# A change to a kernel

A Trainium2 kernel in Tile. Each change is traced through the code before it is run; then its result is given, and at the end why.

## The inputs

From the reference program:

~~~python
D_MODEL = 1024
BATCH = 1
SEQ = 1024
DEPTH = 1
HEAD_DIM = 64
ROPE_THETA = 10000.0
EPS = 1e-6
ATTN_SCALE = HEAD_DIM ** -0.5
Q_BLOCK = 128
DSA_HEADS = 8
DSA_Q_RANK = 256
DSA_KV_RANK = 128
IDX_HEADS = 8
IDX_DIM = 64
IDX_SCALE = IDX_HEADS ** -0.5 * IDX_DIM ** -0.5
DSA_TOPK_MAX = 256
NSA_HEADS = 8
NSA_KV_HEADS = 2
NSA_GROUP = NSA_HEADS // NSA_KV_HEADS
CMP_BLOCK = 32
CMP_STRIDE = 16
SLC_BLOCK = 64
SLC_COUNT = 16
WINDOW = 512
FORCE_BONUS = 1e4
MIX_WIDTH = DSA_HEADS * HEAD_DIM + NSA_HEADS * HEAD_DIM
IN_SIZES = (DSA_Q_RANK, DSA_KV_RANK, IDX_DIM, IDX_HEADS,
            NSA_HEADS * HEAD_DIM, 3 * 2 * NSA_KV_HEADS * HEAD_DIM, NSA_HEADS * 3)
IN_WIDTH = sum(IN_SIZES)
MEM_LEN = 256
XATTN_HEADS = 4
XATTN_HEAD_DIM = 128
D_FF = 4 * D_MODEL
kernel_name = "hybrid_dsa_nsa_memory_block"
~~~

The reference program's inputs, by name, type and shape:

~~~text
x: float32 [1, 1024, 1024]
mem: float32 [1, 256, 1024]
norm1_g: float32 [1, 1024]
w_in: float32 [1, 1024, 1760]
dsa_cq_g: float32 [1, 256]
dsa_ckv_g: float32 [1, 128]
w_dsa_uq: float32 [1, 256, 512]
w_dsa_ukv: float32 [1, 128, 128]
w_idx_q: float32 [1, 256, 512]
idx_k_ln_g: float32 [1, 64]
idx_k_ln_b: float32 [1, 64]
dsa_qn_g: float32 [1, 64]
dsa_kn_g: float32 [1, 64]
nsa_cmp_pe: float32 [1, 2, 32, 64]
w_nsa_cmp: float32 [1, 2, 32, 64, 64]
nsa_qn_g: float32 [1, 64]
nsa_kn_g: float32 [1, 3, 64]
w_out: float32 [1, 1024, 1024]
norm2_g: float32 [1, 1024]
mem_norm_g: float32 [1, 1024]
w_xq: float32 [1, 1024, 512]
w_xk: float32 [1, 1024, 512]
w_xv: float32 [1, 1024, 512]
xq_norm_g: float32 [1, 128]
xk_norm_g: float32 [1, 128]
w_xo: float32 [1, 512, 1024]
norm3_g: float32 [1, 1024]
w_ff_in: float32 [1, 1024, 4096]
w_ff_out: float32 [1, 4096, 1024]
~~~

## The kernel

This version passes the check below. Parts that the changes do not touch are left out, as marked.

~~~python
import math
from contextlib import ExitStack, contextmanager
import numpy as np
import concourse.bass as bass
import concourse.tile as tile
from concourse import mybir
# ... lines 7 to 12 stand in the diff
U16 = mybir.dt.uint16
AF = mybir.ActivationFunctionType
ALU = mybir.AluOpType
AX = mybir.AxisListType
BF = mybir.dt.np(BF16)
PSUM = bass.MemoryType.PSUM
DRAM = bass.MemoryType.DRAM
P = 128
L = 1024
DM = 1024
NT = L // P
PARTS = ((0, 4), (4, 4))
# ... lines 25 to 30 left out
KG = 2
NS = 4
G = 3
RINGS = {
    "p1": {"x4": 4, "st": 2, "relu": 4, "wraw": 4, "whi": 6, "wlo": 6, "c8": 4, "c4": 2, "kraw": 5},
    "p2": {"x4": 3, "relu": 3, "wlo": 4, "c8": 3, "c4": 1, "kraw": 4},
    "dn": {"b4": 4, "h": 12, "relu": 4, "wraw": 2, "whi": 4, "wlo": 4},
    "res": {"b4": 4, "g": 2},
    "d2": {"b4": 4, "xo": 2, "h": 8, "relu": 4, "wraw": 6, "whi": 8, "wlo": 8},
    "d4": {"w": 2, "hh": 10, "hl": 10},
    "d3": {"h": 12, "relu": 2, "wraw": 3, "whi": 9, "wlo": 9},
}
PSUMS = {"p1": {"D": 4, "M": 3, "C": 1}, "main": {"S": 2, "PT": 2, "PV": 1, "D": 2, "M": 1}}
TAGS = {"p1": ("D", "M", "C"), "p2": ("D", "M", "D"), "dn": ("D", "M"), "d2": ("S", "PT"), "d3": ("D", "M")}
PLAN_HEAD = ("ag", "av")
PLAN_MAIN = ("ag",)
# ... lines 47 to 52 stand in the diff
    half = 32
    inv = (10000.0 ** (-(np.arange(half, dtype=np.float32) / np.float32(half)).astype(np.float64))).astype(np.float32)
    ang = (np.arange(L, dtype=np.float32)[:, None] * inv[None, :]).astype(np.float64)
    cos, sin = np.cos(ang).astype(np.float32), np.sin(ang).astype(np.float32)
    c2 = np.concatenate([cos, cos], 1)
    s2 = np.concatenate([-sin, sin], 1)
    end = np.minimum(np.arange(64) * 16 + 31, L - 1)
    i = np.arange(P)
    masks = np.zeros((P, 640), np.float32)
    masks[:, :128] = np.where(i[None, :] > i[:, None], 0.0, BIG)
    masks[:, 512:] = np.where(i[None, :] <= i[:, None], 0.0, BIG)
    tt = np.arange(L).reshape(NT, P)
    n = np.arange(64)
    cm = np.where((n[None, None, :] * 16 + 31 <= tt[:, :, None]) & (n < NCMP), 0.0, BIG).astype(np.float32)
    return {
        "c_ident": np.eye(P, dtype=np.float32),
        "c_trig": np.ascontiguousarray(np.concatenate([cos, s2], 1).reshape(NT, P, 96).transpose(1, 0, 2)),
        "c_ctab": np.tile(np.stack([c2[end], s2[end]], 1), (2, 1, 1)),
# ... lines 71 to 77 stand in the diff
        "dsa_qn_g", "nsa_qn_g", "nsa_kn_g0", "xq_norm_g")
def laid_out(a):
    x = {f"x_T{t}": a["x"][0].reshape(NT, P, DM // P, P)[t].transpose(2, 1, 0) for t in range(NT)}
    g = {"norm1_gT": a["norm1_g"].reshape(DM // P, P).T}
    w = a["w_in"].reshape(DM // 2 // P, 2, P, -1).transpose(0, 2, 1, 3)
    ins = {f"w_in{c}": np.concatenate([w[..., o:o + n] for o, n in parts], -1) for c, parts in W_IN_CHUNKS.items()}
    ws = {}
    for name in TILED:
        m = a[name].reshape(a[name].shape[-2:])
        k, n = m.shape
        ws[name] = m.reshape(k // 2 // P, 2, P, n // 256, 256).transpose(3, 0, 2, 1, 4)
    c = a["w_nsa_cmp"].reshape(2, 2, 8, 2, 64, 64).transpose(0, 3, 4, 2, 1, 5)
    pe = a["nsa_cmp_pe"].reshape(2, 32, 64).transpose(2, 0, 1)
    kn = a["nsa_kn_g"].reshape(3, 64)
    flat = {**{n: a[n].reshape(-1) for n in ROWS if n in a}, **{f"nsa_kn_g{i}": kn[i] for i in range(3)}}
    return {**x, **g, **ins, **ws, "w_cmp": c.reshape(2, P, 8, 2, 64), "pe_T": np.concatenate([pe, pe], 0),
            "rows": np.concatenate([flat[n] for n in ROWS])[None]}
TC_ARGS = {"schedule_with_timeline_sim": True}
PACES = (1.5, 1.35, 1.35, 1.75, 1.75)
REST = 70.0
def drain(gen):
    for _ in gen:
# ... lines 100 to 125 left out
def together(att, fill, projected, first):
    da = df = lead = 0.0
    tile_, need, part, pace = -1, -2, 0, PACES[0]
    la = lf = True
    while la:
        held = part > len(projected)
# ... lines 132 to 173 left out
def build(nc, tc, I, C, out):
    v, s, g, te = nc.vector, nc.scalar, nc.gpsimd, nc.tensor
    ctx = ExitStack()
    W = {n: I[n][0] for n in I}
    cst = ctx.enter_context(tc.tile_pool(name="cst", bufs=1))
    dr = ctx.enter_context(tc.tile_pool(name="dr", bufs=1, space=DRAM))
    psum = {"pool": None, "n": None}
    at_pool = tc.tile_pool(name="at", bufs=1, side="right", reuse_waits="tile")
    at = at_pool.__enter__()
    sp_pool = tc.tile_pool(name="sp", bufs=1, side="right", reuse_waits="tile")
    srow = sp_pool.__enter__()
    pre_pool = tc.tile_pool(name="pre", bufs=1, reuse_waits="tile")
    pre = pre_pool.__enter__()
    p1_pool, p1_psum = tc.tile_pool(name="p1", bufs=1, reuse_waits="tile"), tc.tile_pool(name="ps1", bufs=1, space=PSUM)
    p1 = p1_pool.__enter__()
    psum.update(pool=p1_psum.__enter__(), n=PSUMS["p1"])
    def pst(tag, shape):
        return psum["pool"].tile(shape, F32, tag=tag, name="ps" + tag, bufs=psum["n"][tag],
                                 padded_shape=[P, 512 // int(np.prod(shape[2:]))] + list(shape[2:]))
    def ring(pool, tag, shape, dt=F32):
        n = RINGS[pool.name if isinstance(pool.name, str) else "dn"][tag]
        return pool.tile(shape, dt, tag=tag, name=tag, bufs=n)
    def row(ap):
        return ap[None, :]
    def const(name, shape, pool=cst):
# ... lines 199 to 213 left out
    def mm(o, a, b, start, stop):
        te.matmul(o, a, b, start=start, stop=stop)
    def small(pool, tag, w, dt=F32, bufs=2, p=P):
        return pool.tile([p, w], dt, tag=tag, name=tag, bufs=bufs)
    late = {}
    gains = {"norm1_g": at.tile([P, DM // P], F32, tag="g1", name="g1")}
    nc.scalar.dma_start(gains["norm1_g"], C["norm1_gT"])
    ident = cst.tile([P, P], F32, tag="c_ident", name="c_ident")
    r1 = at.tile([P, NT], F32, tag="r1", name="r1")
    consts = cst.tile([P, 2], F32, tag="consts", name="consts")
    mhalf, ones = consts[:, 0:1], consts[:, 1:2]
# ... lines 225 to 227 left out
    def rsqrt_of(pool, ss, n, w, tag):
        ms = small(pool, tag + "ms", w)
# ... lines 230 to 233 left out
    def split_ps(src, hi, lo, by=None):
        if by is None:
            late["round"] = s.activation(hi, src, AF.Copy).ins
            late["split"] = v.tensor_tensor(lo, src, hi, op=ALU.subtract).ins
        else:
            s.activation(hi, src, AF.Identity, scale=by)
            v.scalar_tensor_tensor(lo, src, by, hi, op0=ALU.mult, op1=ALU.subtract)
    def factor(pool, x_t, junk, r):
# ... lines 242 to 244 left out
        ss = pst("M", [P, 1])
        mm(ss, part_, ones, True, True)
        ms = small(pool, "nms", 1)
        v.tensor_scalar(ms, ss, 1.0 / DM, EPS, op0=ALU.mult, op1=ALU.add)
        g.tensor_tensor(r, ms, mhalf, op=ALU.pow)
# ... lines 250 to 255 left out
    def split_w(raw, hi, lo, by=None, gain=None):
# ... lines 257 to 273 left out
        raw = ring(pool, "wraw", shape)
        for dst, src in srcs:
# ... lines 276 to 290 left out
    def load_split(pool, chunk, h):
        where = ORDER[chunk][h]
        got = []
        for k in (2 * h, 2 * h + 1):
            srcs = made[chunk, k]
            if where == 0:
                both = pre.tile([P, 2, KG, 256], F32R, tag="w", name="w", bufs=2)
                ws = [both[:, a] for a in range(2)]
            elif where == 1:
                ws = [pre.tile(list(src.shape), F32R, tag="w1", name="w1", bufs=4) for src in srcs]
            else:
                ws = [ring(pool, "wlo", list(src.shape), F32R) for src in srcs]
# ... lines 303 to 313 left out
        for dst, src in srcs:
# ... lines 315 to 322 left out
    def to_T(pool, x_t, xs, nk, tags=None):
# ... lines 324 to 336 left out
    def norm_T2(pool, x_t, gb, xs, tags=None):
        ss = small(pool, "nss", 1)
        s.activation(xs[0], x_t.rearrange("p (k c) -> p k c", c=P), AF.Square, accum_out=ss)
        r = rsqrt_of(pool, ss, DM, 1, "n")
        for c in range(0, DM, 512):
            xn = ring(pool, "relu", [P, 512])
            v.scalar_tensor_tensor(xn, x_t[:, c:c + 512], r[:, 0:1], gb[c // 512], op0=ALU.mult, op1=ALU.mult)
            to_T(pool, xn, [x[:, c // P:c // P + 4] for x in xs], 4, tags)
    def tile_of(wsrc, k0, kn, parts, chunk=None):
        if chunk is not None:
            return C[f"{wsrc}{chunk}"][k0 // KG]
# ... lines 348 to 350 left out
        return wsrc[k0 * P:(k0 + kn) * P, c0:c0 + n].rearrange("(k p) n -> p k n", p=P)
    LAST_FIRST = (4, 5, 6, 7, 0, 1, 2, 3)
    def weights(pool, xs, nk, wsrc, parts, chunk=None, ks=None, gain=None):
        w = sum(n for _, n in parts)
        if chunk is not None and (chunk, 0) in made:
            for h in range(nk // KG // 2):
                yield from load_split(pool, chunk, h)
            return
        for k0 in (ks or range(nk))[::KG]:
            kn = min(KG, nk - k0)
            srcs = [(lambda r: r, tile_of(wsrc, k0, kn, parts, chunk))]
            by = None if gain is None else gain[:, k0:k0 + kn]
# ... lines 363 to 368 stand in the diff
        for ci, parts in enumerate(chunks):
            w = sum(n for _, n in parts)
            gr = begun[ci] if begun and ci < len(begun) else list(
                weights(pool, xs, nk, wsrc, parts, None if keep is None else keep + ci, ks, gain))
            for t in range(nt):
                pt = pst(TAGS[pool.name][0], [P, w])
                for i, k in enumerate(ks or range(nk)):
                    if len(xs) == 1:
                        mm(pt, xs[0](t, k), gr[i][0], i == 0, i == nk - 1)
                        continue
                    wh, wl = gr[i]
                    xh, xl = xs[0](t, k), xs[1](t, k)
                    mm(pt, xh, wh, i == 0, False)
                    mm(pt, xh, wl, False, False)
                    mm(pt, xl, wh, False, i == nk - 1)
                consume(ci, t, pt)
                yield nk * (5 - len(xs)) * w / 2400.0
    def row_by_row(pool, xs, nk, nt, wsrc, chunks, consume):
        gs = [list(weights(pool, xs, nk, wsrc, parts)) for parts in chunks]
        for t in range(nt):
            for ci, (parts, gr) in enumerate(zip(chunks, gs)):
                yield from gemm(pool, [lambda _, k, x=x, t=t: x(t, k) for x in xs], nk, 1, wsrc, [parts],
                                lambda c, u, pt, ci=ci, t=t: consume(ci, t, pt), [gr])
    def xT(pool, nt, whole=False):
# ... lines 393 to 396 left out
    def gain(pool, src, tag="x4"):
# ... lines 398 to 411 left out
    ahead = {}
    def load_x(t):
        ahead[t] = small(srow, "S", L, bufs=NS).rearrange("p (k c) -> p k c", c=P)
        return nc.sync.dma_start(ahead[t], C[f"x_T{t}"])
    def norm_ahead(pool):
# ... lines 417 to 422 left out
        for t in range(4, 8):
            ss, ms = small(pool, "nss", 1), small(pool, "nms", 1)
# ... lines 425 to 441 left out
    def project(pool, part, late, st):
        t0, nt = PARTS[part]
        whole = part > 0
        _, xf, xt_of = late.pop("x1") if whole else xT(pre, nt)
        begun = late["first"] if whole else []
        if not whole:
# ... lines 448 to 450 left out
            ws = w_in_of(4)
# ... lines 452 to 468 left out
        ckv = [ring(pool, "c4", [P, nt, P], F32 if whole else F32R) for _ in xf[part:]]
        kraw = [ring(pool, "kraw", [P, 6, 64]) for t in range(nt)]
        KT = []
        sm = late["small"]
        cqg, ckvg, ctab = sm[:, 0:256], sm[:, 256:384], sm[:, 832:960].rearrange("p (a d) -> p a d", d=64)
        kg = sm[:, 384:832].rearrange("p (h d) -> p h d", d=64)
        lnb = kg[:, 6, :]
        qst = []
        def stage_q(k, c, t, pt):
            if t == 0:
                qst[:] = [ring(pool, "x4" if whole else "c8" if k == 0 else "st", [P, nt, 256])]
            if k != 1 and t % 2 == part:
                late["evicted"] = v.tensor_copy(qst[0][:, t, :], pt).ins
            elif k == 1:
                s.activation(qst[0][:, t, :], pt, AF.Identity, scale=r1[:, t0 + t:t0 + t + 1])
            else:
# ... lines 485 to 490 stand in the diff
            if ci in (0, 1):
                w = 256 if ci == 0 else 128
                gn = cqg if ci == 0 else ckvg
                ss = small(pool, "css", 1)
                raw = ring(pool, "relu", [P, 2, 256])
                s.activation(raw[:, 1, :w], pt[:, :w], AF.Square, scale=r_t, accum_out=ss)
                s.activation(raw[:, 0, :w], pt[:, :w], AF.Identity, scale=r_t)
                r = rsqrt_of(pool, ss, w, 1, "c")
                v.scalar_tensor_tensor(raw[:, 1, :w], raw[:, 0, :w], r[:, 0:1], gn, op0=ALU.mult, op1=ALU.mult)
                dst = [c[:, t, :, :] for c in cq] if ci == 0 else [c[:, t:t + 1, :] for c in ckv]
                to_T(pool, raw[:, 1, :], dst, w // P)
            if ci == 1:
                mu = small(pool, "mu", 1)
                v.tensor_reduce(mu, pt[:, 128:192], axis=AX.X, op=ALU.add)
                v.tensor_scalar(mu, mu, -1.0 / 64, None, op0=ALU.mult)
                v.tensor_scalar(kraw[t][:, IDX, :], pt[:, 128:192], mu[:, 0:1], r_t, op0=ALU.add, op1=ALU.mult)
# ... lines 507 to 513 stand in the diff
            if ci == 4:
                kd = ring(pool, "relu", [P, 4, 2, 64])
                s.activation(kd, pt.rearrange("p (a d) -> p a d", d=64)[:, :, None, :].to_broadcast([P, 4, 2, 64]), AF.Identity,
                             scale=r_t)
                p2 = pst("M", [P, 4, P])
                for a in range(4):
                    te.transpose(p2[:, a, :], kd[:, a, :, :].rearrange("p b d -> p (b d)"), ident)
                for kv in range(2):
# ... lines 522 to 539 stand in the diff
                kr = kraw[t]
                ta = ring(pool, "relu", [P, 6, 64])
                s.activation(ta, kr, AF.Square)
                ss = small(pool, "kss", 6)
                v.tensor_reduce(ss, ta, axis=AX.X, op=ALU.add)
                r = rsqrt_of(pool, ss, 64, 6, "k")
                v.tensor_tensor(kr, kr, r[:, :, None].to_broadcast([P, 6, 64]), op=ALU.mult)
                g.tensor_tensor(kr, kr, kg[:, 0:6, :], op=ALU.mult)
                g.tensor_tensor(kr[:, IDX, :], kr[:, IDX, :], lnb, op=ALU.add)
                tb = ring(pool, "relu", [P, 6, 64])
                g.tensor_tensor(halves(ta), halves(kr), cos[:, T, None, None, :].to_broadcast([P, 6, 2, 32]), op=ALU.mult)
                v.tensor_tensor(halves(tb), swap(kr), halves(sin[:, T, :])[:, None, :, :].to_broadcast([P, 6, 2, 32]),
                                op=ALU.mult)
                kd = ring(pool, "x4", [P, 6, 2, 64])
                v.tensor_tensor(kd, ta[:, :, None, :].to_broadcast([P, 6, 2, 64]),
                                tb[:, :, None, :].to_broadcast([P, 6, 2, 64]), op=ALU.add)
                for h0, hn in ((0, 4), (4, 2)):
                    p2 = pst("M", [P, hn, P])
                    for h in range(hn):
                        te.transpose(p2[:, h, :], kd[:, h0 + h, :, :].rearrange("p b d -> p (b d)"), ident)
                    dst = st["K"][:, h0:h0 + hn, CF + T * P:CF + (T + 1) * P]
                    s.activation(dst, p2, AF.Copy)
# ... lines 562 to 567 left out
        for kv in range(0 if part else 2):
            p3 = pe[:, kv, :].rearrange("p (a l) -> p a l", a=2)
            g.tensor_copy(KT[kv][0:64, :, nt * P:], p3[0:64])
            g.tensor_copy(KT[kv][64:128, :, nt * P:nt * P + 15], p3[64:128, :, 1:])
        first = w_in([[(968, 256)]], 4, begun)
# ... lines 573 to 576 left out
        if whole:
            wkv = [[pool.tile([P, P], F32, tag="wkv", name="wkv")]]
            nc.sync.dma_start(wkv[0][0], W["w_dsa_ukv"][:, 0:P])
        else:
            wkv = list(weights(pool, ckv, 1, W["w_dsa_ukv"], [(0, P)]))
# ... lines 582 to 601 left out
    def compress(pool, part, KT, pe, st, ctab):
        t0, nt = PARTS[part]
        m0, nm = t0 * 8, nt * 8
        for kv in range(2):
# ... lines 606 to 622 left out
            dst = cT[:, :, m0 + skip - 1:m0 + nm - 1]
            v.tensor_tensor(dst, dst, c1[:, :, skip:], op=ALU.add)
            p2 = pst("M", [P, P])
            if kv == 0:
                te.transpose(p2[:, 0:64], cT.rearrange("p a n -> p (a n)"), ident[0:64, 0:64])
                ta = ring(pool, "relu", [P, 6, 64])
                ss = small(pool, "kcss", 1)
                s.activation(ta[:, 0, :], p2[:, 0:64], AF.Copy)
                s.activation(ta[:, 1, :], p2[:, 0:64], AF.Square, accum_out=ss)
                r = rsqrt_of(pool, ss, 64, 1, "kc")
                v.tensor_tensor(ta[:, 1, :], ta[:, 0, :], ctab[:, 0, :], op=ALU.mult)
                v.tensor_tensor(halves(ta[:, 2, :]), swap(ta[:, 0, :]), halves(ctab[:, 1, :]), op=ALU.mult)
                v.tensor_tensor(ta[:, 1, :], ta[:, 1, :], ta[:, 2, :], op=ALU.add)
                kcd = ta[:, 4:6, :]
                v.tensor_scalar(kcd, ta[:, 1:2, :].to_broadcast([P, 2, 64]), r[:, 0:1], None, op0=ALU.mult)
                p3 = pst("M", [P, 2, 64])
                te.transpose(p3.rearrange("p a n -> p (a n)"), kcd.rearrange("p a n -> p (a n)"), ident)
                h0 = CMP_WITH[part]
                Kc = st["K"][:, h0:h0 + 2, 0:CF]
                s.activation(Kc, p3, AF.Copy)
                v.tensor_tensor(Kc[64:128], p3[64:128], Kc[64:128], op=ALU.subtract)
            else:
                Vc = st["Vc"][part] = at.tile([P, 2, 2, 64], F32R, tag="Vc", name="Vc", bufs=len(PARTS))
                c2 = ring(pool, "relu", [P, 2, 2, 64])[0:64]
# ... lines 647 to 653 stand in the diff
    def q_rows(aw, t, kind, hg):
        part = part_of(t)
        if aw is None:
            q = late["q"]
            room = small(srow, "S", L, bufs=NS)
            ta, tb = [room[:, c:c + 256].rearrange("p (h d) -> p h d", d=64) for c in (0, 256)]
            qd = room[:, 512:].rearrange("p (h b d) -> p h b d", h=4, b=2)
            tab = pre.tile([P, 2, 64], F32, tag="qt", name="qt")
        else:
            q = small(aw, "qin", 256).rearrange("p (h d) -> p h d", d=64)
            nc.sync.dma_start(q, qraw[kind][part][hg][:, t - PARTS[part][0], :].rearrange("p (h d) -> p h d", d=64))
            ta = small(aw, "qta", 256, bufs=1).rearrange("p (h d) -> p h d", d=64)
            tb = small(aw, "qtb", 256, bufs=1).rearrange("p (h d) -> p h d", d=64)
            qd = small(aw, "qd", 512, bufs=1).rearrange("p (h b d) -> p h b d", h=4, b=2)
            tab = None if kind == 2 else small(aw, "qtab", 128, bufs=1).rearrange("p (a d) -> p a d", d=64)
        if kind == 2:
            A, B = cos[:, t, None, None, :].to_broadcast([P, 4, 2, 32]), sin[:, t, :]
        else:
            g.tensor_tensor(halves(tab[:, 0, :]), halves(qg[:, kind, :]), cos[:, t, None, :].to_broadcast([P, 2, 32]), op=ALU.mult)
            g.tensor_tensor(tab[:, 1, :], sin[:, t, :], qgs[:, kind, :], op=ALU.mult)
            A, B = halves(tab[:, 0, :])[:, None, :, :].to_broadcast([P, 4, 2, 32]), tab[:, 1, :]
            s.activation(ta, q, AF.Square)
            ss, r = [small(aw or pre, n, 4) for n in ("qss", "qr")]
# ... lines 677 to 685 left out
    def q_prep(aw, t, kind, hg):
        qd = late.pop("qd") if "qd" in late else q_rows(aw, t, kind, hg)
        own = ("iqh", "iql", 1) if kind == 2 else ("qh", "ql", 2)
        qh = aw.tile([P, 4, P], F32R, tag=own[0], name=own[0], bufs=own[2])
        ql = aw.tile([P, 4, P], F32R, tag=own[1], name=own[1], bufs=own[2])
        p2 = pst("PT", [P, 4, P])
# ... lines 692 to 695 left out
    def chunks_of(n, ahead=False):
# ... lines 697 to 702 left out
    def index_mask(aw, st, t):
        Wd = (t + 1) * P
        acc = small(aw, "isc", L, bufs=1)
        for hg in range(2):
            qh, ql = q_prep(aw, t, 2, hg)
            for h in range(4):
                for c, n in chunks_of(t + 1):
# ... lines 710 to 715 left out
                    dst = acc[:, c * P:(c + n) * P]
# ... lines 717 to 722 left out
        sc = acc[:, :Wd]
        v.tensor_tensor(acc[:, t * P:Wd], acc[:, t * P:Wd], causal[:, 384:512], op=ALU.subtract)
        bits = sc.bitcast(I16).rearrange("p (n b) -> p n b", b=2)
        mask = small(aw, "dmask", L, BF16)[:, :Wd]
# ... lines 727 to 736 left out
        for half, src in enumerate((hi, lo)):
            c, nd = th[:, half:half + 1], need[:, half:half + 1]
            if half == 1:
                v.tensor_scalar(low, th[:, 0:1], -1.0, None, op0=ALU.mult)
                v.tensor_scalar(mask, hi, low, None, op0=ALU.is_gt, op1=ALU.add, accum_out=cnt)
                v.tensor_scalar(nd, cnt, 2.0, Wd - 2 * TOPK + 1.0, op0=ALU.mult, op1=ALU.add)
                v.scalar_tensor_tensor(lo, hi, low, lo, op0=ALU.is_equal, op1=ALU.mult)
            for b in range(15, -1, -1):
                s.activation(mask, src, AF.Sign, bias=c, accum_out=over)
                s.activation(step, over, AF.Sign, bias=nd)
                s.activation(c, step, AF.Identity, scale=-0.5 * (1 << b), bias=c)
                yield 0.1
        last = small(aw, "tkm", 1)
        v.tensor_scalar(last, th[:, 1:2], -1.0, None, op0=ALU.mult)
        v.tensor_scalar(mask, hi, low, None, op0=ALU.is_gt)
        v.scalar_tensor_tensor(mask, lo, last, mask, op0=ALU.is_gt, op1=ALU.add, accum_out=cnt)
        v.tensor_scalar(cnt, cnt, -1.0, float(TOPK), op0=ALU.mult, op1=ALU.add)
        eq = hi.bitcast(BF16)
        v.tensor_scalar(lo, lo, last, None, op0=ALU.is_equal)
        v.scalar_tensor_tensor(eq, hi, low, lo, op0=ALU.is_equal, op1=ALU.mult)
        v.tensor_tensor_scan(lo, eq, eq, 0.0, op0=ALU.add, op1=ALU.bypass)
        v.scalar_tensor_tensor(eq, lo, cnt[:, 0:1], eq, op0=ALU.is_le, op1=ALU.mult)
        v.tensor_tensor(mask, mask, eq, op=ALU.add)
# ... lines 760 to 766 stand in the diff
            S = small(srow, "S", L, bufs=NS)[:, :nk * P]
            mn = small(aw, "mn", 3, bufs=4)
            for i, (c, n) in enumerate(chunks_of(nk, ahead is not None)):
                f = CF if ahead and i == 0 else 0
                sp = pst("S", [P, f + n * P])
                mv = K(kt0 + c, kt0 + c + n, f)
                mm(sp, qh[hh], mv, True, False)
                mm(sp, ql[hh], mv, False, True)
                if f:
                    ahead(hh, sp[:, 0:f])
                sp = sp[:, f:]
                dst = S[:, c * P:(c + n) * P]
                m = mask(c, n)
                low, so_far = mn[:, i:i + 1], mn[:, i - 1:i] if i else None
                if m is None:
                    v.tensor_scalar(dst, sp, 1.0, so_far, op0=ALU.mult, op1=ALU.min, accum_out=low)
                else:
                    v.tensor_tensor_reduce(out=dst, in0=sp, in1=m, scale=1.0, scalar=so_far if i else 3e38,
                                           op0=ALU.add, op1=ALU.min, accum_out=low)
# ... lines 786 to 795 stand in the diff
            p2 = pst("PT", [P, n, 2, P])
# ... lines 797 to 814 stand in the diff
        return [qh[:, i + a, :] for a in range(2)], [ql[:, i + a, :] for a in range(2)]
    def causal_mask(t):
        return lambda c, n: causal[:, 512 - n * P:] if c + n == t + 1 else None
    def gate_of(st, t, h0, n, br):
        return st["gi"][:, t, :].rearrange("p (h b) -> p h b", b=3)[:, h0:h0 + n, br]
    def nsa(aw, st, t):
        kt0 = max(0, t - 4)
        def win_mask(c, n):
            if kt0 + c + n == t + 1:
                return causal[:, 512 - n * P:]
            return window[:, :n * P] if c == 0 and t >= 4 else None
        def cmp_probs(hg, p):
            S = small(aw, "cS", P, bufs=1).rearrange("p (h n) -> p h n", h=2)
            S2 = small(aw, "cS2", 2 * P, bufs=1).rearrange("p (h b n) -> p h b n", h=2, b=2)
            mn, sums = small(aw, "cmn", 2), small(aw, "csum", 2)
            gate = gate_of(st, t, hg * 4 + 2 * p, 2, 0)
            def head(h, sp):
                v.tensor_tensor_reduce(out=S[:, h, :], in0=sp, in1=cmask[:, t, :], scale=1.0, scalar=1e29,
                                       op0=ALU.add, op1=ALU.min, accum_out=mn[:, h:h + 1])
                s.activation(S[:, h, :], S[:, h, :], AF.Exp, bias=mn[:, h:h + 1], scale=-1.0,
                             accum_out=sums[:, h:h + 1])
            def gated():
                v.tensor_scalar(sums, sums, 1e-30, None, op0=ALU.max)
                v.reciprocal(sums, sums)
                for h in range(2):
                    g.tensor_scalar(S2[:, h], S[:, h, None, :].to_broadcast([P, 2, 64]), sums[:, h:h + 1],
                                    gate[:, h:h + 1], op0=ALU.mult, op1=ALU.mult)
                return S2
            return head, gated
        def cmp_values(pv, hg, S):
# ... lines 845 to 851 stand in the diff
        branches = {SLC: (0, causal_mask(t)), WIN: (kt0, win_mask)}
        with_cmp = CMP_WITH[part_of(t)]
        for hg in range(2):
            units = []
            for p in range(2):
                acc = []
                for h0 in sorted(branches, key=lambda x: x != with_cmp):
                    b, (kt, mk) = h0 // 2, branches[h0]
# ... lines 860 to 866 stand in the diff
                        Ss, cS = Ss
# ... lines 868 to 877 stand in the diff
        for hg in range(2):
            units = []
            for p in range(2):
                def sc(q, p=p):
# ... lines 882 to 892 stand in the diff
        groups = [(t, x) for t in range(NT) for x in chain(nsa(aw, st, t), dsa(aw, st, t))]
        q = groups[0][1][0]()
        late = None
        for i, (t, (_, units)) in enumerate(groups):
            nq = None
            for j, (ws, sc, wv, va) in enumerate(units):
                Ss = sc(q)
                done = t if late is None else late[3]
                yield done, ws
                if late is not None:
                    late[1](late[2])
                    yield done, late[0]
                late = (wv, va, Ss, t)
# ... lines 906 to 910 left out
        yield NT, late[0]
# ... lines 912 to 915 left out
        held = []
# ... lines 917 to 934 left out
    def memory(pool):
# ... lines 936 to 939 left out
        def norms():
            both = pool.tile([P, 2, DM], F32, tag="xh", name="xh")
# ... lines 942 to 949 left out
            for t in range(2):
                ss = [small(pool, "nss", 1) for _ in range(2)]
# ... lines 952 to 961 left out
        def consume_v(ci, t, pt):
            hl = ring(pool, "relu", [P, 2, 256], F32R)
# ... lines 964 to 966 left out
        def consume_k(ci, t, pt):
            raw = ring(pool, "relu", [P, 2, P])
            s.activation(raw, pt.rearrange("p (h d) -> p h d", d=P), AF.Copy)
            sq = ring(pool, "relu", [P, 2, P])
            s.activation(sq, raw, AF.Square)
            ss = small(pool, "xkss", 2)
# ... lines 973 to 976 left out
            hl = ring(pool, "relu", [P, 2, 2, P], F32R)
# ... lines 978 to 982 left out
    def residual_add(x2):
        def add_to(ci, t, pt):
            w = pt.shape[-1]
            dst = x2[t][:, ci * w:(ci + 1) * w]
# ... lines 987 to 991 left out
    def heads(pool, nt, xo_of, stepwise=False):
# ... lines 993 to 1015 left out
        def stored(src, ci):
            hl = [ring(pool, "h", [P, 2, 256], F32R) for _ in range(2)]
# ... lines 1018 to 1020 left out
        def memory_item(ci, t, pt):
            kh, kl = kx["k", ci]
            q = ring(pool, "relu", [P, 2, 2, P])
            p3 = pt.rearrange("p (h d) -> p h d", d=P)
            s.activation(q[:, 1], p3, AF.Square)
            ss = small(pool, "xss", 2)
# ... lines 1027 to 1029 left out
            sc = small(pool, "xsc", 4, bufs=4).rearrange("p (a h) -> p a h", a=2)
# ... lines 1031 to 1041 left out
            nb, sums = small(pool, "xnb", 2), small(pool, "xsum", 2)
# ... lines 1043 to 1045 left out
            for h in range(2):
                s.activation(pr[:, h, :], sp[:, h, :], AF.Exp, bias=nb[:, h:h + 1],
                             scale=sc[:, 0, h:h + 1], accum_out=sums[:, h:h + 1])
# ... lines 1049 to 1053 left out
        def memory_values(ci, us):
# ... lines 1055 to 1057 left out
            for h in range(2):
                p2 = pst(TAGS[pool.name][1], [P, 2, n])
# ... lines 1060 to 1062 left out
                ph, pl = ring(pool, "h", [P, 2, n], F32R), ring(pool, "h", [P, 2, n], F32R)
# ... lines 1064 to 1078 left out
    def between(pool, t0, nt, x2s, keep, res=None, room=None):
# ... lines 1080 to 1116 left out
        consume_q, _ = heads(pool, nt, lambda ci: [x[:, ci * 2:ci * 2 + 2, :] for x in xo])
# ... lines 1118 to 1125 left out
        last = (row_by_row if "res" in late else gemm)(pool, by_tile, 4, nt, "w_xo", four, add_to)
# ... lines 1127 to 1134 left out
        room = pool.tile([P, 4, DM], F32, tag="xl", name="xl")
# ... lines 1136 to 1152 left out
        def rows_out(t, first=None):
# ... lines 1154 to 1167 left out
        mem_norms, keys, values = memory(pool)
# ... lines 1169 to 1171 left out
        _, xf, xt_of = xT(pool, 4, True)
# ... lines 1173 to 1192 left out
    def mlp(pool, t0, nt, x2s, made):
        x2 = [x2s[t0 + t] for t in range(nt)]
        add_to = residual_add(x2)
        (xh, xl), _, xt_of = made["x"]
# ... lines 1197 to 1212 left out
        for f4 in range(8):
# ... lines 1214 to 1235 left out
            for c in range(2):
# ... lines 1237 to 1240 left out
                for t in range(nt):
                    pt = bank(pool, [P, 512])
                    ts_ = slice(t * P, (t + 1) * P)
                    for f in range(4):
                        hh, hl = hs[f]
# ... lines 1246 to 1254 left out
    def mlp_tail(pool, res, x2s, t0, gb3, before_rest, open_wide):
        x2 = {}
        (xh, xl), _, xt_of = xT(pool, 4)
# ... lines 1258 to 1292 left out
        def group(f4, ts, last):
            hs = []
            for pt in features(f4, ts):
# ... lines 1296 to 1299 left out
                hh, hl = ring(pool, "h", [P, n], F32R), ring(pool, "h", [P, n], F32R)
# ... lines 1301 to 1304 left out
            for c in range(2):
                cs = slice(c * 512, (c + 1) * 512)
                ws = []
# ... lines 1308 to 1322 left out
        def seven(wide, f4, sums, fresh, behind_norms):
# ... lines 1324 to 1330 left out
            T = {"B11": 0, "B21": 1, "T1": 2, "B22": 3, "T2": 4, "T3": 5, "T4": 6, "B12": 7}
            def operand(b):
                ws = []
# ... lines 1334 to 1340 left out
            def split_h(x, names):
                n = len(names)
                hh, hl = [ring(wide, "h" + z, [P, 2, 256], F32R) for z in "hl"]
# ... lines 1344 to 1371 left out
            for a, b, to in (("A11", "B11", "P1"), ("A12", "B21", (0, 0)), ("S1", "T1", "P5"), ("S4", "B22", (0, 1)),
                             ("S3", "T3", "P7"), ("S2", "T2", "P6"), ("A22", "T4", (2, 0))):
                ws = operand(b)
                for j in range(2):
# ... lines 1376 to 1379 left out
                    else:
                        dst = sums[to][j] if to in sums else x2[to[0] + j][:, to[1] * 512:(to[1] + 1) * 512]
                        v.tensor_tensor(dst, pt, dst, op=ALU.add)
                    yield 1.3
        def combine(sums):
            def add(dst, src):
# ... lines 1386 to 1401 left out
        banks[pool.name] = ("D", "S", "PT")
        wide, normed = open_wide(), (late["round"], late["split"])
        @contextmanager
        def behind_norms(fresh):
            with ExitStack() as both:
                for ins in normed if fresh else ():
                    both.enter_context(tc.issue_after(ins))
                yield
        sums = {x: [wide.tile([P, 512], F32, tag=f"{x}{j}", name=f"{x}{j}") for j in range(2)] for x in ("P1", "P5", "P6", "P7")}
        for f4 in range(G, 8):
            yield from seven(wide, f4, sums, f4 == G, behind_norms)
        yield from alternate(group(0, (2, 3), False), combine(sums))
        for t in (0, 1):
            nc.sync.dma_start(out[0, (t0 + t) * P:(t0 + t + 1) * P, :], x2[t])
        for f4 in range(1, G):
# ... lines 1417 to 1424 stand in the diff
        "wi": at.tile([P, NT, 8], F32, tag="wi", name="wi"),
        "gi": at.tile([P, NT, 24], F32, tag="gi", name="gi"),
        "dm": {},
        "ix": set(),
# ... lines 1429 to 1434 stand in the diff
    qg = at.tile([P, 3, 64], F32, tag="qg", name="qg")
    rows_of(qg.rearrange("p a d -> p (a d)"), 832)
    v.tensor_scalar(qg[:, 0:2, :], qg[:, 0:2, :], -1.0, None, op0=ALU.mult)
    qgs = at.tile([P, 3, 64], F32, tag="qgs", name="qgs")
    v.tensor_copy(halves(qgs), swap(qg))
    late["small"] = constants()
    late["pe"] = p1.tile([P, 2, 32], F32, tag="pe", name="pe")
    nc.sync.dma_start(late["pe"], C["pe_T"])
    for _ in range(PARTS[0][1]):
        next(head)
    trig = const("c_trig", [P, NT, 96], at)
# ... lines 1446 to 1448 left out
    cmask = const16("c_cmask", [P, NT, 64])
# ... lines 1450 to 1455 left out
    psum.update(pool=ctx.enter_context(tc.tile_pool(name="ps", bufs=1, reuse_waits="tile", space=PSUM)), n=PSUMS["main"])
    aw_pool = tc.tile_pool(name="aw", bufs=1, side="right", reuse_waits="tile")
    dn_pool = tc.tile_pool(name="dn", bufs=1, reuse_waits="tile")
    aw = aw_pool.__enter__()
    projected = []
    late["x2s"] = {}
    def fill():
        for part in range(1, len(PARTS)):
            with tc.tile_pool(name="p2", bufs=1, reuse_waits="tile") as p2:
# ... lines 1465 to 1467 left out
        dn = dn_pool.__enter__()
# ... lines 1469 to 1475 left out
        room = [rows[:, 0, :].rearrange("p (t k n) -> p t k n", t=2, k=8),
# ... lines 1477 to 1483 left out
    res_pool = tc.tile_pool(name="res", bufs=1, side="right", reuse_waits="tile")
# ... lines 1485 to 1488 left out
    d2_pool = tc.tile_pool(name="d2", bufs=1, side="right", reuse_waits="tile")
# ... lines 1490 to 1493 left out
    last = between(d2, 6, 2, x2s, True, res)
    drain(until_first(rest, REST, last, 45.0))
    dn_pool.__exit__(None, None, None)
    d3_pool = tc.tile_pool(name="d3", bufs=1, reuse_waits="tile")
    d3 = d3_pool.__enter__()
    d4_pool = tc.tile_pool(name="d4", bufs=1, side="right", reuse_waits="tile")
# ... lines 1500 to 1502 left out
    drain(alternate(last, mlp_tail(d3, res, x2s, 4, gb3, last, open_wide)))
# ... lines 1504 to 1511 left out
    arrays, I, C = {}, {}, {}
# ... lines 1513 to 1515 left out
        I[name] = nc.dram_tensor(f"in_{name}_dram", a.shape, mybir.dt.from_np(a.dtype), kind="ExternalInput").ap()
# ... lines 1517 to 1525 left out
~~~

## The check

Each version is built for the chip and then run in the instruction-level simulator with its race detector on. The run must end, and the outputs must be finite and agree with the reference within bounds. A version can fail by a data race, a semaphore race, a deadlock, NaN or inf, wrong values, a read of memory that it has not written, or a refusal by the build. The simulator fills memory that was never written with NaN and refuses most reads of bytes that still belong to an earlier tile. Tile gives a tile its slot at its first write; tiles of one tag take their slots in the order in which the code first writes them, while other ready work may be reordered; a deadlock over slots is found when the kernel is built.

## Change 1, to the kernel above

~~~diff
--- before.py
+++ after.py
@@ -7,6 +7,7 @@
 F32 = mybir.dt.float32
 F32R = mybir.dt.float32r
 BF16 = mybir.dt.bfloat16
+F16 = mybir.dt.float16
 U32 = mybir.dt.uint32
 I32 = mybir.dt.int32
 I16 = mybir.dt.int16
@@ -47,6 +48,8 @@
 PLAN_TAIL = ("av",)
 SLC, WIN, DSA, IDX = 0, 2, 4, 5
 CF = 64
+PS = 2.0 ** 15
+TP = PARTS[1][0]
 CMP_WITH = (WIN, SLC)
 _INS = ["x", "mem", "w_dsa_ukv", "w_ff_out", "norm2_g", "mem_norm_g", "xk_norm_g", "norm3_g"]
 def shape_constants():
@@ -71,7 +74,7 @@
         "c_masks": masks.astype(BF),
         "c_cmask": np.ascontiguousarray(cm.transpose(1, 0, 2)).astype(BF),
     }
-W_IN_CHUNKS = {4: [(968, 256)], 0: [(0, 256)], 1: [(256, 200), (1736, 24)], 5: [(1224, 256)], 6: [(1480, 256)],
+W_IN_CHUNKS = {4: [(968, 256)], 0: [(0, 256)], 1: [(256, 200), (1736, 24)], 5: [(1224, 128), (1480, 128)], 6: [(1352, 128), (1608, 128)],
                2: [(456, 256)], 3: [(712, 256)]}
 TILED = ("w_out", "w_xq", "w_xk", "w_xv", "w_xo", "w_dsa_uq", "w_idx_q", "w_ff_in")
 ROWS = ("dsa_cq_g", "dsa_ckv_g", "nsa_kn_g1", "nsa_kn_g1", "nsa_kn_g2", "nsa_kn_g2", "dsa_kn_g", "idx_k_ln_g", "idx_k_ln_b",
@@ -363,6 +366,8 @@
             ws = load_w(pool, [P, kn, w], *srcs, gain=by) if len(xs) == 2 else load_whole(pool, [P, kn, w], *srcs)
             if chunk is not None:
                 keep_split((chunk, k0 // KG), ws)
+            if chunk == 6:
+                late.setdefault("v", []).extend(ws[0][:, k, :] for k in range(kn))
             for k in range(kn):
                 yield [x[:, k, :] for x in ws]
     def gemm(pool, xs, nk, nt, wsrc, chunks, consume, begun=None, keep=None, ks=None, gain=None):
@@ -485,6 +490,43 @@
                 s.activation(qst[0][:, t, :], pt, AF.Copy)
             if t == nt - 1:
                 nc.sync.dma_start(qraw[k][part][c], qst[0])
+        def scale_of(ws, n, by, more, at_):
+            ss = pst("M", [P, 2])[0:n]
+            for i, w in enumerate(ws):
+                m = w.shape[-1] // n
+                sq = ring(pool, "relu", [P, 256], F32R)[:, :m * n]
+                s.activation(sq, w, AF.Square)
+                for j in range(m):
+                    mm(ss, sq[:, j * n:(j + 1) * n], st["one"], i + j == 0, (i, j) == (len(ws) - 1, m - 1))
+            ms, sc = [small(pool, x, 1)[0:n] for x in ("vms", "vsc")]
+            v.tensor_scalar(ms, ss[:, 0:1], by, 1e-30, op0=ALU.mult, op1=ALU.max)
+            if more is not None:
+                v.tensor_tensor(ms, ms, more[0:n], op=ALU.mult)
+                v.tensor_scalar(ms, ms, 1e-30, None, op0=ALU.max)
+            g.tensor_tensor(sc, ms, mhalf[0:n], op=ALU.pow)
+            wide = ring(pool, "relu", [P, P])[0:n]
+            v.tensor_copy(wide, sc.to_broadcast([n, P]))
+            p2 = pst("M", [P, n])
+            te.transpose(p2, wide, ident[0:n, 0:n])
+            a, k = n // 64, slice(at_, at_ + n // 64)
+            s.activation(st["vs"][:, k, :], p2.rearrange("p (g d) -> p g d", d=64), AF.Copy)
+            both = ring(pool, "relu", [P, a, 2, 64])
+            v.tensor_copy(both, st["vs"][:, k, None, :].to_broadcast([P, a, 2, 64]))
+            p3 = pst("M", [P, a, P])
+            for i in range(a):
+                te.transpose(p3[:, i, :], both[:, i].rearrange("p b d -> p (b d)"), ident)
+            v.reciprocal(st["vi"][:, k], p3[:, :, 0])
+            v.tensor_scalar(st["vi"][:, k], st["vi"][:, k], 1.0 / PS, None, op0=ALU.mult)
+        def rows16(src, by, r, dst):
+            raw = ring(pool, "relu", list(src.shape))
+            n = src.shape[1]
+            if r is None:
+                v.tensor_tensor(raw, src, by[:, None, :], op=ALU.mult)
+            else:
+                v.scalar_tensor_tensor(raw.rearrange("p (b g) d -> p b (g d)", g=2), src.rearrange("p (b g) d -> p b (g d)", g=2), r,
+                                       by[:, None, :].to_broadcast([P, n // 2, P]), op0=ALU.mult, op1=ALU.mult)
+            g.tensor_scalar(dst[:, :, 0, :], raw, 1.0, 1.0, op0=ALU.mult, op1=ALU.mult)
+            g.tensor_tensor(dst[:, :, 1, :], raw, dst[:, :, 0, :], op=ALU.subtract)
         def consume(ci, t, pt):
             T = t0 + t
             r_t = r1[:, T:T + 1]
@@ -507,7 +549,7 @@
                 v.tensor_scalar(st["wi"][:, T, :], pt[:, 192:200], r_t, IDX_SCALE, op0=ALU.mult, op1=ALU.mult)
                 v.tensor_scalar(st["gi"][:, T, :], pt[:, 200:224], r_t, -1.0, op0=ALU.mult, op1=ALU.mult)
                 s.activation(st["gi"][:, T, :], st["gi"][:, T, :], AF.Exp)
-                v.tensor_scalar(st["gi"][:, T, :], st["gi"][:, T, :], 1.0, None, op0=ALU.add)
+                v.tensor_scalar(st["gi"][:, T, :], st["gi"][:, T, :], 1.0, 1.0 / PS if whole else 1.0, op0=ALU.add, op1=ALU.mult)
                 v.reciprocal(st["gi"][:, T, :], st["gi"][:, T, :])
             if ci in (2, 3):
                 stage_q(1, ci - 2, t, pt)
@@ -522,18 +564,29 @@
                     src = p2[:, kv * 2:kv * 2 + 2, :]
                     s.activation(KT[kv][0:64, :, t * P:(t + 1) * P], src[0:64], AF.Copy)
                     v.tensor_copy(KT[kv][64:128, :, t * P:(t + 1) * P - 1], src[64:128, :, 1:])
-            if ci in (5, 6):
-                b = ci - 5
-                V = st["V"][b]
-                s.activation(kraw[t][:, 2 * b:2 * b + 2, :], pt[:, :128].rearrange("p (a d) -> p a d", d=64), AF.Identity,
-                             scale=r_t)
-                split_ps(pt[:, 128:256].rearrange("p (a d) -> p a d", d=64), V[:, T, :, 0, :], V[:, T, :, 1, :], r_t)
+            if ci == 5:
+                s.activation(kraw[t][:, 0:4, :], pt.rearrange("p (a d) -> p a d", d=64), AF.Identity, scale=r_t)
+            if ci == 6:
+                p4 = pt.rearrange("p (a d) -> p a d", d=64)
+                if not whole:
+                    split_ps(p4, st["V"][T // 2][:, T % 2, :, 0, :], st["V"][T // 2][:, T % 2, :, 1, :], r_t)
+                if not whole and t == 0:
+                    scale_of(late.pop("v"), 128, 2.0 ** -20, None, 0)
+                rows16(p4, st["vs"][:, 0:2, :].rearrange("p g d -> p (g d)"), r_t, st["V16"][:, T])
         def w_in(chunks, first, begun=None):
             return gemm(pool, xf, DM // P, nt, "w_in", chunks,
                         lambda ci, t, pt: consume(ci + first, t, pt), begun and [begun], first, None, gains["norm1_g"])
         def consume_kv(ci, t, pt):
             s.activation(kraw[t][:, DSA, :], pt[:, :64], AF.Copy)
-            split_ps(pt[:, 64:128], st["Vd"][:, t0 + t, 0, :], st["Vd"][:, t0 + t, 1, :])
+            if not whole:
+                split_ps(pt[:, 64:128], st["Vd"][:, t0 + t, 0, :], st["Vd"][:, t0 + t, 1, :])
+            if not whole and t == 0:
+                big = small(pool, "vg", 1)
+                gg = ring(pool, "relu", [P, P])
+                s.activation(gg, ckvg, AF.Square)
+                v.tensor_reduce(big, gg, axis=AX.X, op=ALU.max)
+                scale_of([wkv[0][0][:, 64:128]], 64, 2.0 ** -23, big, 2)
+            rows16(pt[:, None, 64:128], st["vs"][:, 2, :], None, st["Vd16"][:, t0 + t, None])
         def k_prep():
             for t in range(nt):
                 T = t0 + t
@@ -647,7 +700,12 @@
                 v.tensor_copy(c2, cT[:, :, None, :].to_broadcast([64, 2, 2, 64]))
                 for gg in range(2):
                     te.transpose(p2[:, gg * 64:(gg + 1) * 64], c2[:, gg, :, :].rearrange("p b n -> p (b n)"), ident[0:64, 0:64])
-                split_ps(p2.rearrange("p (a d) -> p a d", a=2), Vc[:, :, 0, :], Vc[:, :, 1, :])
+                src = p2.rearrange("p (a d) -> p a d", a=2)
+                if part:
+                    scaled = ring(pool, "relu", [P, 2, 64])
+                    v.tensor_tensor(scaled, src, st["vs"][:, 0:2, :], op=ALU.mult)
+                    src = scaled
+                split_ps(src, Vc[:, :, 0, :], Vc[:, :, 1, :])
             yield 1.0
     def part_of(t):
         return max(i for i, (a, _) in enumerate(PARTS) if a <= t)
@@ -760,7 +818,7 @@
         v.tensor_scalar(mask, mask, 1.0, -BIG, op0=ALU.subtract, op1=ALU.mult)
         st["dm"][t] = mask
         yield 0.1
-    def scores(aw, qh, ql, K, kt0, nk, mask, gate, ahead=None):
+    def scores(aw, t, qh, ql, K, kt0, nk, mask, gate, ahead=None):
         sums = small(aw, "sums", 2)
         Ss = []
         for hh in range(2):
@@ -786,10 +844,35 @@
             s.activation(S, S, AF.Exp, bias=low, scale=-1.0, accum_out=sums[:, hh:hh + 1])
             Ss.append(S)
         v.reciprocal(sums, sums)
+        if t >= TP:
+            return planes(aw, Ss, sums, gate, nk)
         for hh in range(2):
             g.tensor_scalar(Ss[hh], Ss[hh], sums[:, hh:hh + 1], 1.0 if gate is None else gate[:, hh:hh + 1],
                             op0=ALU.mult, op1=ALU.mult)
         return Ss
+    rooms = {"i": 2}
+    def turned_room(aw):
+        i = rooms["i"] % 4
+        rooms["i"] += 1
+        return small(aw, "pT", 2 * L, F16, 2) if i < 2 else small(at, f"V{i - 2}", 2 * L, F16, 1)
+    def planes(aw, Ss, sums, gate, nk):
+        if gate is None:
+            v.tensor_scalar(sums, sums, PS, None, op0=ALU.mult)
+        else:
+            v.tensor_tensor(sums, sums, gate, op=ALU.mult)
+        Ts = [turned_room(aw)[:, :2 * nk * P].rearrange("p (h k q) -> p h k q", h=2, q=P) for _ in range(2)]
+        room = small(srow, "S", L, bufs=NS).bitcast(F16).rearrange("p (h n) -> p h n", h=2)
+        for hh, S in enumerate(Ss):
+            a, b = room[:, hh][:, :nk * P], S.bitcast(F16)[:, :nk * P]
+            s.activation(a, S, AF.Identity, scale=sums[:, hh:hh + 1])
+            nc.sync.dma_start_transpose(Ts[0][:, hh], a)
+            v.scalar_tensor_tensor(b, S, sums[:, hh:hh + 1], a, op0=ALU.mult, op1=ALU.subtract)
+            nc.sync.dma_start_transpose(Ts[1][:, hh], b)
+        return Ts
+    def values16(pv, Ts, V, kt0, nk, first, last):
+        for i, T in enumerate(Ts):
+            for k in range(nk):
+                mm(pv, V(kt0 + k), T[:, :, k], first and i + k == 0, last and (i, k) == (1, nk - 1))
     def values(aw, pv, Ss, V, kt0, nk, first, last):
         for c in range(0, nk, 2):
             n = min(2, nk - c)
@@ -797,18 +880,22 @@
             for j in range(n):
                 for hh, S in enumerate(Ss):
                     te.transpose(p2[:, j, hh, :], S[:, (c + j) * P:(c + j + 1) * P], ident)
-            ph = aw.tile([P, 2, 2, P], F32R, tag="ph", name="ph", bufs=2)[:, :n]
-            pl = aw.tile([P, 2, 2, P], F32R, tag="pl", name="pl", bufs=2)[:, :n]
+            hl = aw.tile([P, 2, 2, 2, P], F32R, tag="pT", name="pT", bufs=2)
+            ph, pl = hl[:, 0, :n], hl[:, 1, :n]
             split_ps(p2, ph, pl)
             for j in range(n):
                 kt = c + j
                 vv = V(kt0 + kt)
                 mm(pv, vv, ph[:, j], first and kt == 0, False)
                 mm(pv, vv, pl[:, j], False, last and kt == nk - 1)
-    def finish(aw, t, c, pv):
+    def finish(aw, t, c, pv, by):
         oc = small(aw, "oc", 256)[0:64].rearrange("p (h q) -> p h q", h=2)
-        s.activation(oc, pv[64:128], AF.Copy)
-        v.tensor_tensor(oc, pv[0:64], oc, op=ALU.add)
+        if t < TP:
+            s.activation(oc, pv[64:128], AF.Copy)
+            v.tensor_tensor(oc, pv[0:64], oc, op=ALU.add)
+        else:
+            s.activation(oc, pv[64:128], AF.Identity, scale=by[64:128])
+            v.scalar_tensor_tensor(oc, pv[0:64], by[0:64], oc, op0=ALU.mult, op1=ALU.add)
         nc.sync.dma_start(oT_dr[t][c // 4][:, c % 4, :].rearrange("(h d) q -> d h q", h=2), oc)
     def pair(qh, ql, p):
         i = 2 * p
@@ -845,7 +932,9 @@
             p2 = pst("PT", [P, 2, P])
             for h in range(2):
                 te.transpose(p2[:, h, :], S[:, h].rearrange("p b n -> p (b n)"), ident)
-            ph = aw.tile([P, 2, 2, P], F32R, tag="ph", name="cph", bufs=2)[:, 0]
+            ph = (aw.tile([P, 2, 2, 2, P], F32R, tag="pT", name="pT", bufs=2)[:, 0, 0] if t < TP else
+                  at.tile([P, TP, 2, 64], F32R, tag="Vd", name="cph").rearrange("p k l d -> p (k l d)")[:, 0:2 * P].rearrange(
+                      "p (h q) -> p h q", h=2))
             s.activation(ph, p2, AF.Copy)
             v.tensor_tensor(ph[64:128], p2[64:128], ph[64:128], op=ALU.subtract)
             mm(pv, st["Vc"][part_of(t)][:, hg, :, :].rearrange("p l d -> p (l d)"), ph, True, False)
@@ -860,7 +949,7 @@
                     nk, first = t + 1 - kt, h0 == with_cmp
                     def sc(q, h0=h0, b=b, kt=kt, mk=mk, nk=nk, hg=hg, p=p, first=first):
                         head, gated = cmp_probs(hg, p) if first else (None, None)
-                        Ss = scores(aw, *pair(*q, p), lambda c, e, f: st["K"][:, h0 + hg, CF - f + c * P:CF + e * P], kt, nk,
+                        Ss = scores(aw, t, *pair(*q, p), lambda c, e, f: st["K"][:, h0 + hg, CF - f + c * P:CF + e * P], kt, nk,
                                     mk, gate_of(st, t, hg * 4 + 2 * p, 2, b + 1), head)
                         return Ss, gated() if first else None
                     def va(Ss, b=b, kt=kt, nk=nk, hg=hg, p=p, acc=acc, first=first):
@@ -868,10 +957,13 @@
                         if first:
                             acc.append(pst("PV", [P, 2, P]))
                             cmp_values(acc[0], hg, cS)
-                        values(aw, acc[0], Ss, lambda k: st["V"][b][:, k, hg, :, :].rearrange("p l d -> p (l d)"),
-                               kt, nk, False, not first)
+                        V = lambda k: (st["V"][k // 2][:, k % 2] if t < TP else st["V16"][:, k])[:, 2 * b + hg].rearrange("p l d -> p (l d)")
+                        if t < TP:
+                            values(aw, acc[0], Ss, V, kt, nk, False, not first)
+                        else:
+                            values16(acc[0], Ss, V, kt, nk, False, not first)
                         if not first:
-                            finish(aw, t, 4 + hg * 2 + p, acc[0])
+                            finish(aw, t, 4 + hg * 2 + p, acc[0], st["vi"][:, hg:hg + 1])
                     units.append((0.25 * nk + 0.3 * first, sc, 0.45 * nk + 0.9 * first, va))
             yield (lambda hg=hg: q_prep(aw, t, 1, hg)), units
     def dsa(aw, st, t):
@@ -882,11 +974,15 @@
                     mk = causal_mask(t)
                     if t >= 2:
                         mk = lambda c, n: st["dm"][t][:, c * P:(c + n) * P]
-                    return scores(aw, *pair(*q, p), lambda c, e, f: st["K"][:, DSA, CF + c * P:CF + e * P], 0, t + 1, mk, None)
+                    return scores(aw, t, *pair(*q, p), lambda c, e, f: st["K"][:, DSA, CF + c * P:CF + e * P], 0, t + 1, mk, None)
                 def va(Ss, hg=hg, p=p):
                     pv = pst("PV", [P, 2, P])
-                    values(aw, pv, Ss, lambda k: st["Vd"][:, k, :, :].rearrange("p l d -> p (l d)"), 0, t + 1, True, True)
-                    finish(aw, t, hg * 2 + p, pv)
+                    V = lambda k: st["Vd" if t < TP else "Vd16"][:, k, :, :].rearrange("p l d -> p (l d)")
+                    if t < TP:
+                        values(aw, pv, Ss, V, 0, t + 1, True, True)
+                    else:
+                        values16(pv, Ss, V, 0, t + 1, True, True)
+                    finish(aw, t, hg * 2 + p, pv, st["vi"][:, 2:3])
                 units.append((0.25 * (t + 1), sc, 0.45 * (t + 1), va))
             yield (lambda hg=hg: q_prep(aw, t, 0, hg)), units
     def attention(aw, st):
@@ -1417,8 +1513,13 @@
             yield from group(f4, (2, 3), f4 == G - 1)
     st = {
         "K": at.tile([P, 6, CF + L], F32R, tag="K", name="K"),
-        "V": [at.tile([P, NT, 2, 2, 64], F32R, tag=f"V{b}", name=f"V{b}") for b in range(2)],
-        "Vd": at.tile([P, NT, 2, 64], F32R, tag="Vd", name="Vd"),
+        "V": [at.tile([P, TP // 2, 4, 2, 64], F32R, tag=f"V{i}", name=f"V{i}") for i in range(2)],
+        "Vd": at.tile([P, TP, 2, 64], F32R, tag="Vd", name="Vd"),
+        "V16": at.tile([P, NT, 4, 2, 64], F16, tag="V16", name="V16"),
+        "Vd16": at.tile([P, NT, 2, 64], F16, tag="Vd16", name="Vd16"),
+        "vs": pre.tile([P, 3, 64], F32, tag="vs", name="vs"),
+        "vi": at.tile([P, 3], F32, tag="vi", name="vi"),
+        "one": at.tile([P, 2], F32R, tag="one", name="one"),
         "Vc": {},
         "cT": [at.tile([64, 2, 64], F32, tag=f"cT{kv}", name=f"cT{kv}") for kv in range(2)],
         "cb": [at.tile([64, 1], F32, tag=f"cb{kv}", name=f"cb{kv}") for kv in range(2)],
@@ -1429,6 +1530,7 @@
     }
     for kv in range(2):
         v.memset(st["cT"][kv], 0.0)
+    v.memset(st["one"].bitcast(F32), 1.0)
     plan.update(w=PLAN_HEAD, i=1)
     head = project(p1, 0, late, st)
     next(head)
~~~

### Trace

1. Hunks in order.
 - F16, PS = 2^15 and TP = 4 are added.
 - `W_IN_CHUNKS` 5 and 6 are regrouped: 5 holds both key blocks, 6 both value blocks.
 - `weights` records chunk 6 slices in `late["v"]`.
 - `scale_of` and `rows16` are new: rings `relu`, `vms`, `vsc`, PSUM tag `M`, and `vs`, `vi`, `one`.
 - `gi` gains 1/PS for part 1.
 - `consume` and `consume_kv` fill V, Vd, V16 and Vd16.
 - `compress` scales Vc for part 1.
 - `scores` branches to `planes` at t >= 4: S, `pT`, `V0`, `V1`, DMA transposes, F16 matmuls.
 - `values` and `cmp_values` use `pT`; `cph` takes tag `Vd`.
 - `finish` multiplies by `vi`.
 - `st` is resized.

2. Columns. The old chunk 5 was 1224..1479, its first 128 columns K and its last 128 V. The new chunk 5 is 1224..1351 plus 1480..1607, so `kraw[t][:, 0:4, :]` receives slots 0,1 and 2,3 as before. Chunk 6 gives `p4` index 2*b + kv, and the reader uses `[:, 2 * b + hg]`. These agree. Both chunks still sum to 256 columns, and `tile_of` with a chunk reads the regrouped DRAM array.

3. Does `late["v"]` exist at `late.pop("v")`? In part 0 `gemm` builds `gr` from `weights`, with k0 = 0, 2, 4, 6 and kn = 2, so eight slices of [P, 256] are recorded before `consume` at t = 0. Four tiles are still held for t = 1..3, so they are not released. The pop runs once, at T = 0.

4. `scale_of`, n = 128. m = 2; trips (i, j) run from (0,0), start true, through (3,1), to (7,1), stop true. Each `sq` is released by its two matmuls. The stationary is [P,128] and the moving `one` is [P,2], both F32R; the output is [128,2] in one M bank. `one` is filled by the memset before the first `project`. Then `wide` [128,P] is transposed to [P,128], so every partition holds all scales; `vs[:, 0:2]` is [P,2,64]. `p3` is [P,2,P], and column 0 gives the scale for (b d), so `vi[:, 0:2]` is 1/(scale*PS). M has three buffers and ss, p2, p3 are sequential. For n = 64, m = 1 and k = 2:3; `wide[0:64]` with `ident[0:64, 0:64]` matches. No GpSimd operand is in PSUM: `ms`, `sc` and `raw` are SBUF. Whether the builder objects to an F32R operand set through an F32 view is not shown.

5. Range. The scale is 2^10/sqrt(ss). A normalised row has norm at most 32, so |v| scaled is at most 32*1024 = 32768, inside fp16. For DSA the factor is 2^11.5/sqrt(ss*big) and the norm at most sqrt(128*big), again 32768. Probabilities times PS are at most 32768. No overflow follows.

6. Do the scales cancel? For DSA, `planes` multiplies `sums` by PS; `finish` divides by scale*PS. For NSA at t >= 4, gi becomes PS/(1+e), which carries PS into both window/select branches and the compressed branch. Vc for part 1 is multiplied by `vs[:, 0:2]`; cT covers all blocks, and t >= 4 reads Vc[1]. All three addends in `pv` share one scale per hg. At t < 4, gi and Vc are unscaled and `finish` keeps the old arm. The factors cancel.

7. V16 readers at t >= 4 use k = 0..7. Part 0 writes T = 0..3 and part 1 writes T = 4..7, through `rows16` on both. V, read only at t < 4, is written for T = 0..3 as `V[T // 2][:, T % 2]`. `vs` lives in `pre`; `load_split` in part 1 still allocates there, while the exit line is left out.

8. Slot bytes. V0 is 2*4*2*64*4 = 4096; the turned room is 2048*2 = 4096. `pT` is 1024*4 = 4096 both ways. Vd and cph are 4*2*64*4 = 2048. In `at`, the value tiles took 16384 + 4096 = 20480; now they take 8192 + 2048 + 8192 + 2048 = 20480, plus `vi` and `one`. In `aw`, ph and pl took 8192 and pT takes 8192. `pre` grows by 768. The full total cannot be formed.

9. Does a turned room overwrite live V? The counter starts at 2: the first unit of t = 4 takes V0 and V1. The still pending unit is the last DSA unit of t = 3, which reads Vd and pT, not V. The NSA values of t = 3 are already in the code. Unit 1 takes pT twice, after that DSA `values`. cph's first write at t = 4 comes in unit 0's `va`, after the last Vd read. Mid trip: unit u+2 reuses unit u's rooms, and `va(u)` is written before `sc(u+2)`.

10. S slots at the switch: NS = 4. The last t = 3 unit holds two, unit 0 of t = 4 takes two, and `room` is a fifth, written in the code before the `values` that release the first. Is this a cycle? Those `values` need their S, PT, PV, pT and `oc`; none comes from `planes` of t = 4, which fills V0 and V1. They are ready work that may be scheduled ahead of the write to `room`, and no S tile stands between. The cycle does not close. Later units hold no S past `planes`: scores, Exp, two scalings and two transposes free them.

11. `b` overlays S: element j is written at byte 2j while S[j] is read at byte 4j, so writes trail reads. fp32 input with two tensor sources excludes the split-port mode; the Trainium skill's VectorE page limits that mode to single-source operations. The activation reads S before, and `b` needs `a`, so the order is a data dependency. Head hh uses its own half of `room`.

12. DMA transposes: 2-byte dtype and SBUF destination, as the Trainium skill's DMA page requires; here on 128 partitions and issued on SP only, so every one is in a single stream. Output [P, nk, P] from [P, nk*P] gives key-major blocks; with nk = 8, 2*nk*P = 2048 fills the room exactly. `T[:, :, k]` is [P,2,P] moving, V16 [P,128] stationary, both F16. The stop flag falls on (1, nk-1); NSA's start belongs to the compressed matmul and DSA's to i+k = 0.

13. `finish` reads `by[64:128]` beside `pv[64:128]` and `by[0:64]` beside `pv[0:64]`; one PSUM tensor per instruction. `rows16` shapes [P,2,128] and [P,1,64] agree, and `Vd16[:, T, None]` is [P,1,2,64].

14. Weighing: no fault follows from the printed lines. The riskiest access is the fifth S tile, closed by the independence of the pending `values`; next come the unseen space total and the end of `pre`. The forecast is a pass.

Verdict before the run: it passes the check (chance of passing: 72 in 100).

### Result

The version passed the check.

## Why change 1 passed

A near version deadlocked:

~~~text
DeadlockException: Deadlock detected!
Tile wraw_8637 (needed by I-8638, InstDMACopy from kernel.py::279) is waiting for a slot of tag 'wraw' (without tag= or offset=, a tile's tag is its name) of pool 'dn' (bufs=2); all of that tag's slots are held by wraw_8625, wraw_8631.
Tile b4_14373 (needed by I-14375, InstDMACopy from kernel.py::1198) is waiting for a slot of tag 'b4' (without tag= or offset=, a tile's tag is its name) of pool 'dn' (bufs=4); all of that tag's slots are held by b4_5072, b4_5074, b4_6748, b4_7572.
[cut]
~~~

From that version to this one:

~~~diff
--- before.py
+++ after.py
@@ -851,5 +851,5 @@
                             op0=ALU.mult, op1=ALU.mult)
         return Ss
-    rooms = {"i": 0}
+    rooms = {"i": 2}
     def turned_room(aw):
         i = rooms["i"] % 4
~~~

The easiest place to break is the crossing from t = 3 to t = 4. `attention` calls `Ss = sc(q)` before `late[1](late[2])`, so `planes` for the first t = 4 unit is written ahead of `values` for the last t = 3 DSA unit. Those `values` still need `tag="pT"` (bufs=2). `rooms = {"i": 2}` gives that first unit `V0` and `V1`, whose last readers, the t = 3 NSA `values`, are already in the code. The next unit takes `pT` after the pending `values`.

With `{"i": 0}` both `pT` tiles of the first t = 4 unit come before those of the pending `values` in the order of first writes. The first of them is first written by a transpose of `a` out of `room`, the fifth `S` tile of step 10, the second by a transpose of `b`, which needs `a`; and the pending `values` wait behind these tiles for `pT`. The cycle closes at `PV`: the unit would hold both `pT` slots until its `values16`, which write a `PV` tile (bufs 1) that comes after the t = 3 unit's, and that earlier `PV` tile is completed only by `values` waiting for `pT`. The rule, from the section on the check, is that tiles of one tag are first written in code order, together with the slot counts in the code.

The one-line difference ties the near deadlock to this choice. The printed part of its message names only `wraw` and `b4` of pool `dn`, likely work held up behind it; `pT` is not named there.

On later trips `va(u)` is written before `sc(u+2)`, so reuse stays ordered.

On a chip. No chip run of this version is shown, and a pass in the simulator leaves that open.

The trace in hindsight. Steps 9 and 10 decided it: step 9 put unit 0 in `V0` and `V1` and unit 1 in `pT` after the pending `values`; step 10 noted that none of what those `values` need comes from `planes` of t = 4. Step 14 ranked the fifth `S` tile as riskiest, while the near run shows the room choice to be the fragile one; the `S` argument itself stands. The result settles for this build the doubts in steps 4, 7 and 8: the F32 view of `one`, the life of `pre`, and the space total. Steps 7 and 8 rested partly on left-out lines.

To carry over. When a software pipeline writes the next unit's scores before the previous unit's values and the buffer scheme changes between them, check at the switch that the new unit does not take the slots of a tag which the pending unit has still to write.
